# A change to a kernel

A Trainium2 kernel in raw Bass. Each change is traced through the code before it is run; then its result is given, and at the end why.

## The inputs

From the reference program:

~~~python
D_MODEL = 1024
BATCH = 1
SEQ = 256
DEPTH = 2
N_MIXERS = 2
N_HEADS = 16
HEAD_DIM = D_MODEL // N_HEADS
BLOCK_Q = 128
POOL_WINDOWS = (2, 4, 8, 16)
N_POOL_GROUPS = len(POOL_WINDOWS)
POOL_GROUP = D_MODEL // N_POOL_GROUPS
D_FF = 2816
PLE_DIM = 256
EPS = 1e-6
CHUNK = 64
Q_BLOCK = 128
ROPE_THETA = 10000.0
LN_EPS = 1e-5
RMS_EPS = 1e-6
DN_ALPHA = (2 * DEPTH) ** 0.25
DN_BETA = (8 * DEPTH) ** -0.25
N_MLA = (DEPTH + 1) // 2
N_DSA = DEPTH // 2
MLA_HEADS = 8
MLA_NOPE = 128
MLA_ROPE = 64
MLA_V = 128
MLA_Q_RANK = 384
MLA_KV_RANK = 256
MLA_IN = MLA_Q_RANK + MLA_KV_RANK + MLA_ROPE
DSA_HEADS = 8
DSA_HEAD_DIM = D_MODEL // DSA_HEADS
IDX_HEADS = 8
IDX_DIM = 64
DSA_TOPK_MAX = 256
DSA_HD = DSA_HEADS * DSA_HEAD_DIM
DSA_IN = 3 * DSA_HD + IDX_HEADS * IDX_DIM + IDX_DIM + IDX_HEADS
PEER_HEADS = 8
PEER_NKEYS = 128
PEER_EXPERTS = PEER_NKEYS * PEER_NKEYS
PEER_QDIM = 256
PEER_TOPK = 16
PEER_TOK_BLOCK = 128
_drawn_inputs = setup_inputs
def setup_inputs(seed=0):
    out = dict(first_inputs(seed))
    for name, value in second_inputs(seed + 1).items():
        if name != "x":
            out[name + "_2"] = value
    return out
def setup_inputs(seed=0):
    import zlib
    import numpy as np
    out = dict(_drawn_inputs(seed))
    spreads = {}
    factors = {'q_norm': 3.008,
     'k_norm': 3.19,
     'norm_ple': 3.528,
     'mla_q_norm_2': 8.0,
     'mla_kv_norm_2': 8.0}
    for name, (base, spread) in spreads.items():
        noise = np.random.default_rng([zlib.crc32(name.encode()), seed]).standard_normal(out[name].shape)
        drawn = base * np.exp(spread * noise) if base else spread * noise
        out[name] = __import__('jax').numpy.asarray(drawn.astype(out[name].dtype))
    for name, factor in factors.items():
        out[name] = (out[name] * factor).astype(out[name].dtype)
    return out
~~~

## The kernel

This version passes the check below. Parts that the changes do not touch are left out, as marked.

~~~python
import numpy as np
from contextlib import ExitStack, contextmanager
import concourse.bass as bass
from concourse import mybir
F32 = mybir.dt.float32
F32R = mybir.dt.float32r
U32 = mybir.dt.uint32
ALU = mybir.AluOpType
ACT = mybir.ActivationFunctionType
AX_X = mybir.AxisListType.X
P = 128
D = 1024
T = 256
TB = T // P
HALVES = 2
PARTS = TB * HALVES
KD = D // P
DEPTH = 2
D_FF = 2816
FC = D_FF // P
HEADS, HD = 16, 64
WINDOWS = (2, 4, 8, 16)
EPS, LN_EPS = 1e-6, 1e-5
ALPHA = (2 * DEPTH) ** 0.25
Q_RANK, KV_RANK, ROPE = 384, 256, 64
H2 = 8
IDX = 64
KEEP = min(256, T // 4)
NK = 128
K16 = 16
UNIT = 1024
RAW, SPLIT = 6, 4
PAIR = 384
NEG = -1e30
# ... lines 35 to 40 stand in the diff
G_LN = G_NORM + 8 * KD
N_CONST = G_LN + 2 * DEPTH * 2 * KD
ARENA = NK * T
A_Q, A_K, A_V, A_QT, A_KT = 0, 2048, 4096, 6144, 8192
A_STAY, A_LOGW = 10240, 16384
A_LN, A_SOFT = 22528, 25600
A_STICKC, A_TERMS = 27136, 27776
A_FFN = 24576
A_XN, A_SQ = 28672, 30720
A_POOLC, A_SCALE = 10240, 12288
M_C, M_QR, M_ROT, M_QRT, M_KRD, M_KRT, M_RA, M_RB, M_SM, M_PT, M_ROPE = (
    0, 2048, 3072, 10240, 11264, 11520, 12288, 13312, 16384, 19456, 27136)
S_I, S_IROT, S_IT, S_KID, S_KIT, S_RA, S_RB, S_SM, S_PT, S_QROT, S_KROT, S_IDX, S_ROPE, S_RELU, S_W, S_SEL = (
    12288, 13568, 10240, 11264, 11520, 14592, 16640, 18688, 21760, 24832, 18688, 26880, 27648, 30720,
    31488, 32256)
E_Q, E_SK, E_S = 0, 4096, 28672
X_P0, X_P1, X_CA, X_CB, X_I1, X_I2, X_G = 0, 256, 512, 768, 1024, 1280, 1536
STICK_COLS, ROPE_COLS = PAIR + 2 * P, 768
def unit_plan():
    ffn = 3 * FC
    plan = []
    for i in range(DEPTH):
        plan += [("ffn", ffn)]
        plan += [("qkv", 3 * KD), ("wo", KD)] if i == 0 else [("pool", KD), ("grp", 2)]
        plan += [("ffn", ffn), ("gate", KD), ("ple", 3)]
    plan += [("mla_in", KD), ("mla_qr", 2), ("mla_qn", 3), ("mla_kn", 2), ("mla_v", 2), ("mla_o", KD)]
    plan += [("peer_q", 16), ("down", NK), ("up", NK)]
    plan += [("dsa_in", 4 * KD), ("dsa_o", KD)]
    plan += [("peer_q", 16), ("down", NK), ("up", NK)]
    return plan
SPREAD = 8
PAIRS = 3
POOL_HOT, ACT_HOT = 2, 2
TOPK_STEPS = 14
KEPT_MLA = 3 + 1 + 1
N_UNITS = sum(n for _, n in unit_plan()) + SPLIT
N_UNITS += N_UNITS % RAW
def unit_at(name, n):
    at = 0
    for part, count in unit_plan():
        if part == name:
            if n == 0:
                return at
            n -= 1
        at += count
    raise ValueError(name)
DOWN_1, UP_1 = unit_at("down", 1), unit_at("up", 1)
QUERY_1 = unit_at("peer_q", 1)
FFN_AT = [unit_at("ffn", n) for n in range(2 * DEPTH)]
FFN_HEAD, FFN_TURNS = 4, 3 * (FC - 2)
def source(u):
    for at in FFN_AT:
        if at + FFN_HEAD <= u < at + FFN_HEAD + FFN_TURNS:
            return u - 2 if (u - at - FFN_HEAD) % 3 == 2 else u + 1
    return u
RELAY_IN, RELAY_OUT = 6, 6
A_RELAY_IN, A_RELAY_OUT = 0, 6144
RELAY_PLAN = [2] + [2, 1] * 10 + [0]
PER_FFN = sum(RELAY_PLAN)
ITEMS = TB * H2
PICKS = ITEMS * K16
ROW_RING, DIAG_RING, GROUP = 9, 8, 2
COPIES_MLA, COPIES_UP = 16, 96
FIRST_SLOT, FIRST_PIECES, PAIRED = 1, (4, 3, 2), 35
def topk_plan():
    pieces = [(j, 0) for j in range(9)]
    for n in range(1, ITEMS):
        pieces += [(j, n) for j in range(3)]
        if n > 1:
            pieces += [(7, n - 1), (8, n - 1)]
        pieces += [(j, n) for j in range(3, 7)]
    pieces += [(7, ITEMS - 1), (8, ITEMS - 1)]
    plan = [[] for _ in range(FIRST_SLOT)]
    at = 0
    while at < len(pieces):
        u = len(plan) - FIRST_SLOT
        n = FIRST_PIECES[u] if u < len(FIRST_PIECES) else 2 if at < PAIRED else 1
        plan.append(pieces[at:at + n])
        at += n
    return plan + [[]] * (2 * H2 + NK - len(plan))
# ... lines 121 to 127 left out
GROUPS = [range(p, p + GROUP) for p in range(0, PICKS - SINGLES, GROUP)] + [range(p, p + 1)
                                                                              for p in range(PICKS - SINGLES, PICKS)]
PAIRED_GROUPS = (PICKS - SINGLES) // GROUP
# ... lines 131 to 134 left out
        self.eng, self.at, self.step, self.i = eng, dict(start), {}, None
# ... lines 136 to 138 left out
    def after(self, sem, n=1):
        self.at[sem.name] = self.at.get(sem.name, 0) + n
# ... lines 141 to 154 left out
def program(nc, stream, x_in_dram, consts, stickc, poolc, scalec, ropec, lnc, subkeys, out):
    with ExitStack() as ctx:
# ... lines 157 to 161 left out
        second_hot = ctx.enter_context(nc.sbuf_tensor("second_hot", [P, HOT, 4, NK], F32))
        raw = ctx.enter_context(nc.sbuf_tensor("raw", [P, RAW, UNIT], F32))
        split_room = ctx.enter_context(nc.sbuf_tensor("split_room", [P, SPLIT, UNIT], F32))
        def in_place(name, shape, offset):
            return nc.alloc_sbuf_tensor_at(name, shape, F32R, offset=offset)
        act_both = in_place("act_both", [P, 2, KD, T], hots_at)
        act_hi, act_lo = act_both[:, 0], act_both[:, 1]
        w_lo = in_place("w_lo", [P, RAW, UNIT], raw_at)
        w_hi = in_place("w_hi", [P, SPLIT, UNIT], raw_at + 4 * RAW * UNIT)
        h_hi = in_place("h_hi", [P, 2, T], base + 4 * (A_FFN + 4 * T))
        h_lo = in_place("h_lo", [P, 2, T], base + 4 * (A_FFN + 6 * T))
        def sb(name, shape, dt=F32):
            return ctx.enter_context(nc.sbuf_tensor(name, shape, dt))
        def sem(name):
            return ctx.enter_context(nc.semaphore(name))
        x = sb("x", [P, TB, D])
        cst = sb("cst", [P, N_CONST])
        zero = sb("zero", [1, P], F32R)
        small = sb("small", [P, 96])
        stats = sb("stats", [P, 48])
        pad = sb("pad", [P, 2048])
        hot = sb("hot", [P, 4, T])
        rank = sb("rank", [P, 112])
        rank_u = sb("rank_u", [P, 80], U32)
        ps = ctx.enter_context(nc.psum_tensor("ps", [P, 8, 512], F32))
        landed = [sem(f"landed{s}") for s in range(RAW)]
        hi_done = sem("hi_done")
        lo_done = sem("lo_done")
        unit_used = sem("unit_used")
        x_in = [sem(f"x_in{b}") for b in range(TB)]
        consts_in, stick_in, pool_in, rope_in, ln_in, subkeys_in = (
            sem(n) for n in ("consts_in", "stick_in", "pool_in", "rope_in", "ln_in", "subkeys_in"))
        first_ln_in = sem("first_ln_in")
        act_step = sem("act_step")
        sigma_ready = sem("sigma_ready")
        dve_step = sem("dve_step")
        x_ready = sem("x_ready")
        stat_ready = sem("stat_ready")
        mean_ready = sem("mean_ready")
        part_done = sem("part_done")
        var_ready = sem("var_ready")
        rstd_ready = sem("rstd_ready")
        scale_ready = sem("scale_ready")
        rows_ready = sem("rows_ready")
        turned = sem("turned")
        turned_hi = sem("turned_hi")
        act_ready = sem("act_ready")
        turned_kept = sem("turned_kept")
        acc_kept = sem("acc_kept")
        low_kept = sem("low_kept")
        sum_ready = sem("sum_ready")
        silu_done = sem("silu_done")
        h_ready = sem("h_ready")
        h_hi_ready = sem("h_hi_ready")
        h_lo_ready = sem("h_lo_ready")
        z_done = sem("z_done")
        ln_done = sem("ln_done")
        terms_ready = sem("terms_ready")
        size_done = sem("size_done")
        stay_ready = sem("stay_ready")
        c_done = sem("c_done")
        w_exp = sem("w_exp")
        o_done = sem("o_done")
        o_hi = sem("o_hi")
        i_done = sem("i_done")
        relu_done = sem("relu_done")
        relu_used = sem("relu_used")
        s_done = sem("s_done")
        s_used = sem("s_used")
        max_ready = sem("max_ready")
        e_done = sem("e_done")
        p_ready = sem("p_ready")
        p_turned = sem("p_turned")
        p_kept = sem("p_kept")
        scores_done = sem("scores_done")
        work_kept = sem("work_kept")
        scores_taken = sem("scores_taken")
        best_ready = sem("best_ready")
        gates_exp = sem("gates_exp")
        eh_hi = sem("eh_hi")
        blank_ready = sem("blank_ready")
        blanked = sem("blanked")
        value_ready = sem("value_ready")
        scattered = [sem(f"scattered{b}") for b in range(TB)]
        gates_in = [sem(f"gates_in{s}") for s in range(GATE_RING)]
        weighted = sem("weighted")
        eh_ready = sem("eh_ready")
        out_done = sem("out_done")
        relay_in = [sem(f"relay_in{s}") for s in range(RELAY_IN)]
        relay_out = [sem(f"relay_out{s}") for s in range(RELAY_OUT)]
        relay_turned = sem("relay_turned")
        query_kept = sem("query_kept")
        score_kept = sem("score_kept")
        index_ready = sem("index_ready")
        row_in = [sem(f"row_in{s}") for s in range(ROW_RING)]
        up_copied = [sem(f"up_copied{s}") for s in range(2)]
        dot_done = sem("dot_done")
        gelu_done = sem("gelu_done")
        weight_ready = sem("weight_ready")
        diag_ready = sem("diag_ready")
        up_used = sem("up_used")
        x_turned = sem("x_turned")
        query_in = [sem(f"query_in{u}") for u in range(2 * H2)]
        ident = cst[:, IDENT:IDENT + P]
        iota = cst[:, IOTA:IOTA + P]
        def area(at, n):
            return arena[:, at:at + n]
        def tok(at, n):
            return area(at, TB * n).rearrange("p (b n) -> p b n", b=TB)
        def blk(at, n, w=T):
            return area(at, n * w).rearrange("p (k t) -> p k t", k=n)
        def acc(s, n=D):
            return ps[:, 4 * s:4 * s + 4, :].rearrange("p (b h) c -> p b (h c)", b=TB)[:, :, 0:n]
        sq = tok(A_SQ, D)
        xT = blk(A_XN, KD)
        q_tok, k_tok, v_tok = tok(A_Q, D), tok(A_K, D), tok(A_V, D)
        qT, kT = blk(A_QT, KD), blk(A_KT, KD)
        silu, prod = blk(A_FFN, 2), blk(A_FFN + 2 * T, 2)
        gate_up_sum, gate_up_low = blk(A_FFN + 8 * T, 2, 2 * T), blk(A_FFN + 12 * T, 2, 2 * T)
        def two(a):
            return a.rearrange("p (n t) -> p n t", n=2)
        keep = arena[:, :].rearrange("p (c t) -> p c t", t=T)
        stay, logw = blk(A_STAY, HEADS, PAIR), blk(A_LOGW, HEADS, PAIR)
        sigma = tok(A_Q, D)
        ln_g, ln_b = pad[:, 0:D], pad[:, D:2 * D]
        N_PAIRS = HEADS // 2
        stick_ring = blk(A_LN, 8, PAIR)
        neg_tri, neg_ones = area(A_TERMS, P), area(A_TERMS + P, P)
        neg_mask = area(A_TERMS + 2 * P, P)
        def logit(p):
            r = 2 * (p % 4)
            return ps[:, r:r + 2, 0:PAIR]
        def mixed(p):
            r = 2 * (p % 4)
            return ps[:, r:r + 2, PAIR:PAIR + P]
        def sizes(p):
            return stick_ring[:, 2 * (p % 4):2 * (p % 4) + 2, :]
        QUERY_SLOTS = RAW + SPLIT + 2
        query_x = first_hot.rearrange("p s n k -> p (s n k)").rearrange("p (k t) -> p k t", t=T)
        query_room = second_hot.rearrange("p s n k -> p (s n k)")
        def query_unit(u):
            s = u % QUERY_SLOTS
            if s < RAW:
                return raw[:, (QUERY_1 + s) % RAW, :]
            if s < RAW + SPLIT:
                return split_room[:, s - RAW, :]
            at = UNIT * (s - RAW - SPLIT)
            return query_room[:, at:at + UNIT]
        near = pad[:, 0:HOT * 4 * NK].rearrange("p (s n) -> p s n", n=NK)
        gate_cells = nc.dram_tensor("gate_cells", [NK * NK * T, 1], F32)
        token = sb("token", [P, TB])
        cell, experts = hot[:, 0, :].bitcast(U32), hot[:, 1, :]
        both_rows = nc.dram_tensor("both_rows", [NK * NK, 2 * D], F32)
        index = area(E_INDEX, PICKS).bitcast(U32)
        dots, gelus, gates, weights = (hot[:, n, :] for n in range(4))
        diags, row = blk(E_DIAG, DIAG_RING, NK), blk(E_ROWS, ROW_RING, 2 * D)
        def half(h):
            return slice(D // HALVES * h, D // HALVES * h + D // HALVES)
        def column(n):
            return PICKS // TB * (n % TB) + K16 * (n // TB)
        def item_units(n):
            u = Q_EARLY + n
            return [] if n % 2 or u >= 2 * H2 else [v for v in (u, u + 1) if v < 2 * H2]
        block = ctx.enter_context(nc.Block())
        @block.sync
        def _(sp):
            for b in range(TB):
                sp.dma_start(x[:, b, :], x_in_dram[P * b:P * b + P, :]).then_inc(x_in[b], 16)
            sp.dma_start(cst[:, :], consts).then_inc(consts_in, 16)
            for u in range(RAW):
                sp.dma_start(raw[:, u, :], stream[source(u)]).then_inc(landed[u], 16)
            def feed(first, end):
                turns = (end - first) // RAW
                if turns:
                    with sp.Fori(0, turns) as i:
                        for u in range(first, first + RAW):
                            sp.wait_ge(unit_used, i * RAW + (u - RAW + 1))
                            sp.dma_start(raw[:, u % RAW, :], stream[i * RAW + source(u)]).then_inc(landed[u % RAW], 16)
                for u in range(first + RAW * turns, end):
                    sp.wait_ge(unit_used, u - RAW + 1)
                    sp.dma_start(raw[:, u % RAW, :], stream[source(u)]).then_inc(landed[u % RAW], 16)
            at = RAW
            for f in FFN_AT:
                if at < f + FFN_HEAD:
                    feed(at, f + FFN_HEAD)
                    at = f + FFN_HEAD
                feed(at, f + FFN_HEAD + FFN_TURNS)
                at = f + FFN_HEAD + FFN_TURNS
            feed(at, QUERY_1)
            for u in range(2 * H2):
                if u < RAW:
                    sp.wait_ge(unit_used, QUERY_1 + u - RAW + 1)
                elif u < QUERY_SLOTS:
                    sp.wait_ge(unit_used, QUERY_1)
                else:
                    sp.wait_ge(unit_used, QUERY_1 + u - QUERY_SLOTS + 1)
                sp.dma_start(query_unit(u), stream[QUERY_1 + u]).then_inc(query_in[u], 16)
            sp.wait_ge(x_ready, PARTS * 4 * DEPTH + TB * 2 * DEPTH)
            sp.dma_start(out.rearrange("(b p) d -> p b d", b=TB), x[:, :, :]).then_inc(out_done, 16)
            sp.wait_ge(out_done, 16)
        @block.gpsimd
        def _(pool):
            t = Tally(pool)
            pool.wait_ge(consts_in, 16)
            def power(src, dst, n, ready=rstd_ready):
                pool.wait_ge(var_ready, t.after(var_ready))
                pool.tensor_tensor(small[:, dst:dst + n], small[:, src:src + n],
                                   cst[:, HALF:HALF + 1].broadcast_to([P, n]), ALU.pow).then_inc(ready, 1)
            def norm(ready=rstd_ready):
                for b in range(TB):
                    power(b, 16 + b, 1, ready)
            def x_changed(n=PARTS):
                pool.wait_ge(x_ready, t.after(x_ready, n))
            def relay(f):
                first = f * PER_FFN
                def load(n):
                    s = (first + n) % RELAY_IN
                    if n >= RELAY_IN:
                        pool.wait_ge(relay_turned, first + n - RELAY_IN + 1)
                    pool.dma_start(area(A_RELAY_IN + UNIT * s, UNIT),
                                   stream[DOWN_1 + first + n]).then_inc(relay_in[s], 16)
                for n in range(RELAY_IN):
                    load(n)
                for n in range(PER_FFN):
                    s = (first + n) % RELAY_OUT
                    pool.wait_ge(relay_turned, first + n + 1)
                    for a in range(4):
                        rows = both_rows[P * (first + n):P * (first + n) + P, T * a:T * a + T]
                        pool.dma_start(rows.rearrange("(c r) k -> r c k", r=32),
                                       arena[32 * a:32 * a + 32, A_RELAY_OUT + UNIT * s:A_RELAY_OUT + UNIT * s + UNIT]
                                       .rearrange("r (c k) -> r c k", c=4)).then_inc(relay_out[s], 16)
                    if n + RELAY_IN < PER_FFN:
                        load(n + RELAY_IN)
            def relayed(f):
                for s in range(RELAY_OUT):
                    pool.wait_ge(relay_out[s], 64 * len(range(s, (f + 1) * PER_FFN, RELAY_OUT)))
            def blank():
                pool.wait_ge(blank_ready, 1)
                cells = gate_cells.rearrange("(n p f) o -> n p (f o)", p=P, f=4 * T)
                for n in range(NK * NK * T // (P * 4 * T)):
                    pool.dma_start(cells[n], hot[:, :, :].rearrange("p n t -> p (n t)")).then_inc(blanked, 16)
            def scatter_gates():
                pool.wait_ge(blanked, NK * NK * T // (P * 4 * T) * 16)
                for n in range(ITEMS):
                    pool.wait_ge(value_ready, n + 1)
# ... lines 407 to 412 stand in the diff
            def load_gates(copies):
                rows = gate_cells.rearrange("(c i t) o -> c i (t o)", c=NK, i=NK)
                for b in range(TB):
                    pool.wait_ge(scattered[b], 16 * PICKS // TB)
                for c in range(NK):
                    if c >= GATE_RING:
                        pool.wait_ge(weighted, c - GATE_RING + 1)
                    pool.dma_start(hot[:, c % GATE_RING, :], rows[c]).then_inc(gates_in[c % GATE_RING], 16)
                    copy_up(copies[len(copies) * c // NK:len(copies) * (c + 1) // NK])
                    if c == NK // 2:
                        x_changed(TB)
                        pool.dma_start(pad[:, :], lnc[1]).then_inc(ln_in, 16)
            def copy_up(units):
                for n in units:
                    if n >= 2:
                        pool.wait_ge(up_copied[n % 2], 16 * (n // 2))
                    pool.dma_start(both_rows[P * n:P * n + P, D:2 * D], stream[UP_1 + n]).then_inc(up_copied[n % 2], 16)
            def gather():
                for s in range(2):
                    pool.wait_ge(up_copied[s], 16 * NK // 2)
                for n in range(ITEMS):
                    pool.wait_ge(index_ready, n + 1)
                    for k in range(K16):
                        p = K16 * n + k
                        if p >= ROW_RING:
                            pool.wait_ge(up_used, p - ROW_RING + 1)
                        at = bass.IndirectOffsetOnAxis(ap=index[:, p:p + 1], axis=0)
                        pool.indirect_dma_start(row[:, p % ROW_RING, :], None, both_rows[:, :],
                                                at).then_inc(row_in[p % ROW_RING], 16)
            for i in range(DEPTH):
                norm()
                relay(2 * i)
                x_changed()
                norm(scale_ready)
                relayed(2 * i)
                if i == 0:
                    pool.dma_start(area(A_STICKC, STICK_COLS), stickc).then_inc(stick_in, 16)
                else:
                    pool.dma_start(area(A_POOLC, 2048), poolc).then_inc(pool_in, 16)
                    pool.dma_start(area(A_SCALE, D), scalec).then_inc(pool_in, 16)
                if i == 0:
                    power(32, 64, 32)
                    power(32, 64, 32)
                    blank()
                x_changed()
                norm()
                relay(2 * i + 1)
                x_changed()
                norm(scale_ready)
                relayed(2 * i + 1)
                x_changed()
            for i in range(DEPTH):
                at = M_ROPE if i == 0 else S_ROPE
                pool.dma_start(area(at, ROPE_COLS), ropec).then_inc(rope_in, 16)
                if i == 1:
                    pool.dma_start(pad[:, :], lnc[2 * i]).then_inc(ln_in, 16)
                if i == 0:
                    power(0, 16, 4)
                    copy_up(range(COPIES_MLA))
                else:
                    copy_up(range(COPIES_MLA + COPIES_UP, NK))
                norm()
                pool.dma_start(area(E_SK, 2048), subkeys[i]).then_inc(subkeys_in, 16)
                if i == 1:
                    t.skip(x_ready, TB)
                if i == 1:
                    gather()
                    pool.dma_start(pad[:, :], lnc[2 * i + 1]).then_inc(ln_in, 16)
                    norm()
                    x_changed(TB)
                    continue
                scatter_gates()
                load_gates(range(COPIES_MLA, COPIES_MLA + COPIES_UP))
                norm()
                x_changed(TB)
        @block.scalar
        def _(act):
            t = Tally(act, {unit_used.name: -SPLIT})
            units = [0]
            def step(ins):
                ins.then_inc(act_step, 1)
                act.wait_ge(act_step, t.after(act_step))
            def split(n=1):
                for _ in range(n):
                    u = units[0]
                    units[0] += 1
                    act.wait_ge(landed[u % RAW], t.after(landed[u % RAW], 16))
# ... lines 500 to 634 left out
            def exp_gates(n, at):
                act.wait_ge(best_ready, t.after(best_ready))
                e = gates[:, at:at + K16]
# ... lines 638 to 645 left out
            def gathered():
# ... lines 647 to 652 left out
                def diagonals(g):
                    act.wait_ge(weight_ready, g + 1)
                    for p in GROUPS[g]:
                        if p >= DIAG_RING:
                            act.wait_ge(up_used, p - DIAG_RING + 1)
                        act.activation(diags[:, p % DIAG_RING, :], ident, ACT.Copy,
                                       scale=weights[:, p:p + 1]).then_inc(diag_ready, 1)
# ... lines 660 to 664 left out
                for n in range(ITEMS):
                    units = item_units(n)
                    for g in range(K16 // GROUP):
                        pair = K16 // GROUP * n + g
# ... lines 669 to 672 left out
                        if g == (2 if n else 3) and n + 1 < ITEMS:
                            exp_gates(n + 1, K16 * (n + 1))
# ... lines 675 to 717 left out
            for i in range(DEPTH):
# ... lines 719 to 804 left out
                for u in range(2 * H2):
# ... lines 806 to 811 left out
                    if u in EXP_AT:
                        exp_gates(EXP_AT[u], column(EXP_AT[u]))
                keep_scores(H2 - 1)
                for c in range(NK):
# ... lines 816 to 824 left out
                    if u in EXP_AT:
                        exp_gates(EXP_AT[u], column(EXP_AT[u]))
# ... lines 827 to 838 left out
        def _(dve):
# ... lines 840 to 1056 left out
            def layer_norm(rows=False, pending=1):
                if rows:
                    dve.wait_ge(up_used, PICKS)
# ... lines 1060 to 1116 left out
            for i in range(DEPTH):
# ... lines 1118 to 1220 left out
                def scratch(n):
                    room = area(E_ROWS + 2 * D * (ROW_RING - 1), 2 * D) if (i, n) == (1, 0) else pad
                    return (room[:, X_P1:X_P1 + T], room[:, X_CA:X_CA + T], room[:, X_CB:X_CB + T],
                            room[:, X_P0:X_P0 + 2 * T].rearrange("p (k a) -> p k a", a=K16),
                            room[:, X_I1:X_I1 + 2 * K16])
                val, best, idx_f, ab_f = rank[:, 0:32], rank[:, 32:48], rank[:, 48:80], rank[:, 80:112]
                idx_u, pos, ab_u = rank_u[:, 0:32], rank_u[:, 32:48], rank_u[:, 48:80]
                grid = lambda a: a.rearrange("p (a b) -> p a b", a=K16)
                row16 = lambda a: a.unsqueeze(1).broadcast_to([P, K16, K16])
                col16 = lambda a: a.unsqueeze(2).broadcast_to([P, K16, K16])
                i16 = cst[:, IOTA:IOTA + K16]
                def scores_of(n):
                    return area(E_S + T * n, T)
                def picks_of(n):
                    at = K16 * n if i == 1 else column(n)
                    return slice(at, at + K16)
# ... lines 1237 to 1280 left out
                def decode(n):
                    _, _, _, eq, key = scratch(n)
                    step(dve.tensor_tensor(eq, i16.unsqueeze(1).broadcast_to([P, 2 * K16, K16]),
                                           ab_f.unsqueeze(2).broadcast_to([P, 2 * K16, K16]), ALU.is_equal))
                    for f in range(2):
                        half = eq[:, K16 * f:K16 * f + K16, :]
                        ins = dve.tensor_tensor(half, half, row16(idx_f[:, K16 * f:K16 * f + K16]), ALU.mult)
# ... lines 1288 to 1291 left out
                    if i == 1:
                        dve.scalar_tensor_tensor(index[:, c], key[:, K16:2 * K16], float(NK), key[:, 0:K16],
                                                 ALU.mult, ALU.add).then_inc(index_ready, 1)
                    else:
                        step(dve.scalar_tensor_tensor(experts[:, c], key[:, K16:2 * K16], float(NK), key[:, 0:K16],
# ... lines 1297 to 1303 left out
                def merge(n, half):
                    mine, h, b = picks_of(n), n // TB, n % TB
                    first = slice(column(b), column(b) + K16 * h)
                    sums = pad[:, X_G:X_G + K16]
                    for lo in (0, 4) if h else ():
                        if h > 4:
                            for k in range(8 * half + lo, 8 * half + lo + 4):
                                k_ = mine.start + k
                                ins = dve.scalar_tensor_tensor(
                                    pad[:, X_CA:X_CA + K16 * h], experts[:, first], experts[:, k_:k_ + 1],
                                    gates[:, first], ALU.is_equal, ALU.mult, accum_out=sums[:, k:k + 1])
                                step(ins)
                        else:
                            at = mine.start + 8 * half + lo
                            same = pad[:, X_CA:X_CA + 4 * K16 * h].rearrange("p (k e) -> p k e", k=4)
                            old = lambda a: a[:, first].unsqueeze(1).broadcast_to([P, 4, K16 * h])
                            new = experts[:, at:at + 4].unsqueeze(2).broadcast_to([P, 4, K16 * h])
# ... lines 1321 to 1323 left out
                    if half and h:
                        dve.tensor_tensor(weights[:, mine], gates[:, mine], sums, ALU.add).then_inc(value_ready, 1)
                    elif half:
                        dve.tensor_copy(weights[:, mine], gates[:, mine]).then_inc(value_ready, 1)
# ... lines 1328 to 1333 left out
                def rows_gathered():
                    def weigh(g):
                        dve.wait_ge(gelu_done, g + 1)
                        c = slice(GROUPS[g][0], GROUPS[g][-1] + 1)
                        dve.tensor_tensor(weights[:, c], gelus[:, c], gates[:, c], ALU.mult).then_inc(weight_ready, 1)
# ... lines 1339 to 1352 left out
                    for n in range(ITEMS):
                        for k in range(K16):
                            p = K16 * n + k
# ... lines 1356 to 1360 left out
                            elif n and k in (0, 2, 4) and n + 1 < ITEMS:
                                chain[4 + k // 2](n + 1)
                            elif k in (8, 10, 12, 14) and n + 2 < ITEMS:
                                chain[k // 2 - 4](n + 2)
                            if p < PICKS - SINGLES:
                                if p % GROUP == GROUP - 1 and p >= GROUP:
                                    weigh(p // GROUP - 1)
                            else:
                                g = PAIRED_GROUPS + p - (PICKS - SINGLES)
# ... lines 1370 to 1409 left out
        def _(pe):
# ... lines 1411 to 1647 left out
            for i in range(DEPTH):
# ... lines 1649 to 1767 left out
                def rows_gathered():
                    def use_rows(g):
                        for p in GROUPS[g]:
                            n = p // K16
                            pe.wait_ge(diag_ready, p + 1)
                            pe.wait_ge(row_in[p % ROW_RING], 16 * (p // ROW_RING + 1))
                            for half in range(2):
                                ins = pe.matmul(ps[:, 2 * (n % 2) + half, :], diags[:, p % DIAG_RING, :],
                                                row[:, p % ROW_RING, D + 512 * half:D + 512 * half + 512],
                                                start=n < 2 and p % K16 == 0,
                                                stop=n >= ITEMS - 2 and p % K16 == K16 - 1)
# ... lines 1779 to 1783 left out
                    for n in range(ITEMS):
                        units = item_units(n)
                        for g in range(K16 // GROUP):
                            pair = K16 // GROUP * n + g - 1
# ... lines 1788 to 1926 left out
    for at, dim in ((0, ROPE), (512, P)):
# ... lines 1928 to 1963 left out
~~~

## The check

Each version is built for the chip and then run in the instruction-level simulator with its race detector on. The run must end, and the outputs must be finite and agree with the reference within bounds. A version can fail by a data race, a semaphore race, a deadlock, NaN or inf, wrong values, a read of memory that it has not written, or a refusal by the build. The simulator fills memory that was never written with NaN and refuses most reads of bytes that still belong to an earlier tile. The race detector takes semaphore waits and drains, with what follows from them, as order. Queue order serves between TensorE's matmuls and transposes, except in the row-tile case below; on another engine it does not order a compute instruction's write after an earlier compute instruction's read, whatever the distance. It also counts as data races, when nothing orders them, two engines on one PSUM bank and 32-partition quadrant, reads included; two matmuls from different row tiles of one tiling mode into one bank and quadrant; and two Pool instructions in which different Q7 cores both read or both write the same 16 partitions, the cores being counted from each operand's start partition. A wait on an engine's compute instruction covers its earlier compute instructions. Most reads of SBUF or PSUM bytes last written under another tensor's name are refused, padding included.

## Change 1, to the kernel above

~~~diff
--- before.py
+++ after.py
@@ -35,6 +35,7 @@
 TAKEN = -3e38
 TURN = 12
 RING = 6
+AFOOT = 4
 HOT = 4
 IDENT, IOTA, HALF, ONE, QG, KG, G_MLA = 0, 128, 256, 257, 258, 259, 260
 G_NORM = 265
@@ -407,6 +408,10 @@
                     if n >= TB:
                         pool.wait_ge(scattered[n % TB], 16 * K16 * (n // TB))
                     for k in range(K16):
+                        if n and k < AFOOT:
+                            pool.wait_ge(scattered[(n - 1) % TB], 16 * (K16 * ((n - 1) // TB) + K16 - AFOOT + k + 1))
+                        elif k >= AFOOT:
+                            pool.wait_ge(scattered[n % TB], 16 * (K16 * (n // TB) + k - AFOOT + 1))
                         q = column(n) + k
                         pool.indirect_dma_start(gate_cells[:, :], bass.IndirectOffsetOnAxis(ap=cell[:, q:q + 1], axis=0),
                                                 weights[:, q:q + 1], None).then_inc(scattered[n % TB], 16)
~~~

### Trace

1. Hunk 1 adds the Python constant `AFOOT = 4`; it touches no buffer. Hunk 2, inside `scatter_gates()` on the Pool queue, adds one `pool.wait_ge` before each scatter except those with `n == 0, k < 4`. It touches the semaphores `scattered[0]` and `scattered[1]`. The indirect DMA, its operands `cell`, `weights`, `gate_cells`, and its `.then_inc(scattered[n % TB], 16)` stay as they were.

2. Constants: TB = 2, H2 = 8, so ITEMS = 16, K16 = 16 and PICKS = 256. Item n increments `scattered[n % 2]` by 16 for each of 16 scatters, 256 per item. Each semaphore serves 8 items and ends at 2048. The later wait `16 * PICKS // TB` is 2048, which agrees.

3. Can a threshold exceed what has been issued, so that Pool stops for ever? For n = 0, k = 4 the wait is `scattered[0]` >= 16*(0+4-4+1) = 16, with four scatters issued (64 available). For k = 15 it is 16*12 = 192, with 15 issued (240). For n = 1, k = 0 the wait is `scattered[0]` >= 16*(0+16-4+0+1) = 208; k = 3 asks 256; item 0 issued exactly 256. For n = 1, k = 4 it is `scattered[1]` >= 16.

4. A middle trip, n = 7: k = 0 waits on `scattered[0]`, (n-1)//2 = 3, so 16*(48+13) = 976; k = 3 waits 1024, the total of items 0, 2, 4, 6. Then k = 4 waits on `scattered[1]` >= 16*(48+1) = 784, with 52 scatters issued there (832). Last trip, n = 15, k = 15: 16*(112+12) = 1984, with 127 issued (2032). Every threshold lies below or at issued scatters that need nothing further from Pool. No cycle arises here.

5. Do the retained waits still fit? For n = 2 the old line asks `scattered[0]` >= 256, already demanded at n = 1, k = 3. `value_ready` is awaited once per item as before, and nothing printed makes its producer depend on a later Pool instruction within the item. The hang question closes on the counts of steps 3 and 4.

6. Are the memory accesses altered? The scatter sources and destinations are unchanged, and only waits are added, so no access loses an order. Shapes and legality are unchanged as well.

7. What does each new wait prove? At n = 0, k = 4, scatters k = 0, 1, 2 and 3 are all in flight, all adding to `scattered[0]`, and nothing waited between them. The wait is for 16 out of a possible 64. The Trainium skill's DMA page states that a DMA adds its 16 as separate completions from SDMA engines that finish independently, and that with two DMAs in flight on one semaphore a wait for the first's count can be filled by the second's early completions. So 16 may come from scatter 0, from scatter 1, or from a mixture.

8. Could queue order on Pool settle it? The same page says DMAs through one engine or queue are not ordered in completion, and nothing orders them across the engines. The threshold 16 is therefore not tied to one set of increments. That matches a wait that different increments can meet.

9. How do the older waits avoid this? The old line `16 * K16 * (n // TB)` is met only when every scatter issued so far on that semaphore has completed: at n = 2, 256 of 256 issued. `up_copied[n % 2]` has one copy outstanding at its wait. `row_in` and `gates_in` have one semaphore for each ring slot. `relayed` and `blanked` wait for full totals. The new intermediate waits are the printed places on a DMA semaphore with several DMAs outstanding below their total.

10. The new waits at n >= 1, k = 0, 1, 2 share the fault: 208, 224 and 240 out of 256 issued, with four, three and two scatters possibly outstanding. Only k = 3, at 256, is a full total.

11. Weighing: no deadlock, no illegal operand, no lost memory order, and data values would still be right because only waits are added and the full 2048 is still awaited before gates are read. The fault met first is the wait `scattered[0]` >= 16 at n = 0, k = 4, which several outstanding scatters can satisfy on any schedule. The forecast is a semaphore race there. The remaining doubt is whether the detector treats the scatters on one Pool queue as completing in order.

Verdict before the run: it fails with a semaphore race (chance of passing: 20 in 100).

### Result

The version failed with a semaphore race.

~~~text
SemaphoreRace: Pool (I-1704) waits for semaphore $168 scattered0 >= 16, which can be met by Pool (I-1692) (incremented it to 16) and also by Pool (I-1701) (incremented it to 64): on hardware the wait may pass after either.
~~~

## Trying a fix

Step 7 found it: the waiting Pool (I-1704) is the wait at `n == 0`, `k == 4` on `scattered0` for 16, while Pool (I-1692), incrementing to 16, and Pool (I-1701), to 64, are the first and fourth scatters. Step 10's waits share the slip, so each scatter afoot needs its own semaphore.

~~~diff
--- before.py
+++ after.py
@@ -244,5 +244,5 @@
         blanked = sem("blanked")
         value_ready = sem("value_ready")
-        scattered = [sem(f"scattered{b}") for b in range(TB)]
+        scattered = [sem(f"scattered{s}") for s in range(AFOOT)]
         gates_in = [sem(f"gates_in{s}") for s in range(GATE_RING)]
         weighted = sem("weighted")
@@ -406,18 +406,15 @@
                 for n in range(ITEMS):
                     pool.wait_ge(value_ready, n + 1)
-                    if n >= TB:
-                        pool.wait_ge(scattered[n % TB], 16 * K16 * (n // TB))
                     for k in range(K16):
-                        if n and k < AFOOT:
-                            pool.wait_ge(scattered[(n - 1) % TB], 16 * (K16 * ((n - 1) // TB) + K16 - AFOOT + k + 1))
-                        elif k >= AFOOT:
-                            pool.wait_ge(scattered[n % TB], 16 * (K16 * (n // TB) + k - AFOOT + 1))
+                        p = K16 * n + k
+                        if p >= AFOOT:
+                            pool.wait_ge(scattered[p % AFOOT], 16 * (p // AFOOT))
                         q = column(n) + k
                         pool.indirect_dma_start(gate_cells[:, :], bass.IndirectOffsetOnAxis(ap=cell[:, q:q + 1], axis=0),
-                                                weights[:, q:q + 1], None).then_inc(scattered[n % TB], 16)
+                                                weights[:, q:q + 1], None).then_inc(scattered[p % AFOOT], 16)
             def load_gates(copies):
                 rows = gate_cells.rearrange("(c i t) o -> c i (t o)", c=NK, i=NK)
-                for b in range(TB):
-                    pool.wait_ge(scattered[b], 16 * PICKS // TB)
+                for s in range(AFOOT):
+                    pool.wait_ge(scattered[s], 16 * PICKS // AFOOT)
                 for c in range(NK):
                     if c >= GATE_RING:
~~~

Each wait now asks for everything issued on its slot, and the slot's next increment follows it. Before scatter `p`, all through `p - 4` are complete, which includes item `n - 2`, so the removed item wait is covered. Each of four slots ends at 1024, matching `load_gates`. Two more semaphores are needed. The remaining risk is a left-out line that waits on `scattered` with the old total of 2048; this seems unlikely. Chance of passing: 91 in 100.

The patched version passed the check.

The run confirms that four semaphores, each awaited at its full issued total, close the race; the patched version was not run on a chip. The patch cures the fault and keeps the limit of four scatters in flight. The dropped item wait is covered, since the slot waits reach back through scatter `p - 4`. The forecast guessed that no left-out line waits for 2048 on `scattered`, and the run ended without a deadlock.

## Why change 1 failed

The deciding rule is in the message and in the Trainium skill's DMA page: SDMA engines finish independently, so with two DMAs in flight on one semaphore a later one's early completions can fill an earlier one's count. Before the change the scatters were protected by `16 * K16 * (n // TB)`, the full total issued on that semaphore at that point.

On a chip the wait may pass before scatter 0 has landed, so the limit of four in flight is not kept. Data are not shown to suffer: `load_gates` still waits for 2048 on both semaphores before any read, and the scatters had no such wait among them before the change.

The trace in hindsight. The forecast before the first run was right, and step 7 decided it. The thresholds in steps 3 and 4 recount correctly: 16, 192, 208 to 256, 976, 1024, 784 and 1984. Step 10 gives 208, 224 and 240 out of 256 for every `n >= 1`, but those figures hold only at `n = 1` and `n = 2`; at `n = 3` they are 464, 480 and 496 out of 512. The fault is the same there, and the waits at `k >= 4`, which step 10 does not list, share it. Step 9's claims about `up_copied`, one copy outstanding on each semaphore, and about the full totals of `relayed` and `blanked` hold against the printed lines. The result settles the doubt in step 11: the detector does not treat the scatters on the Pool queue as completing in order. The patched version keeps that queue and passes with full totals on each semaphore.

To carry over. When a change adds a wait on a DMA semaphore to limit how many DMAs are in flight, check that every increment which the threshold does not count is ordered after the wait, or after the increments that it counts. Asking for everything issued on that semaphore so far, with the next increment behind the wait, meets this; a smaller count over DMAs with no order among their completions does not tell which of them has landed.
